# A change to a kernel

A Trainium2 kernel in Tile. Each change is traced through the code before it is run; then its result is given, and at the end why.

## The inputs

From the reference program:

~~~python
D_MODEL = 1024
BATCH = 1
SEQ = 512
DEPTH = 1
N_META = 16
ATTN_HEADS = 4
ATTN_DK = 64
ATTN_DV = 2 * ATTN_DK
ATTN_WIDTH = ATTN_HEADS * ATTN_DV
CONV_WIDTH = D_MODEL - ATTN_WIDTH
CONV_K = 3
MIX_WIDTH = ATTN_WIDTH + CONV_WIDTH
Q_COLS = ATTN_HEADS * 2 * ATTN_DK
K_COLS = Q_COLS
V_COLS = ATTN_WIDTH
IN_COLS = Q_COLS + K_COLS + V_COLS + 3 * CONV_WIDTH
Q_BLOCK = 128
REL_BUCKETS = 32
REL_MAX_DIST = 128
PEER_HEADS = 8
PEER_NKEYS = 128
PEER_N = PEER_NKEYS * PEER_NKEYS
PEER_DQ = 256
PEER_TOPK = 16
PEER_CHUNK = 256
DEEPNORM_ALPHA = (2 * DEPTH) ** 0.25
DEEPNORM_BETA = (8 * DEPTH) ** -0.25
LN_EPS = 1e-5
RMS_EPS = 1e-5
NEG_BIG = -1e30
kernel_name = "hymba_diffattn_shortconv_peer_deepnorm"
_first_inputs = setup_inputs
_narrow_inputs = setup_inputs
~~~

The reference program's inputs, by name, type and shape:

~~~text
x: float32 [1, 512, 1024]
meta_tokens: float32 [16, 1024]
ln_in_g: float32 [1024]
ln_in_b: float32 [1024]
rel_bias: float32 [32, 4]
w_in: float32 [1, 1024, 3072]
conv_w: float32 [1, 3, 512]
lambda_q1: float32 [1, 64]
lambda_k1: float32 [1, 64]
lambda_q2: float32 [1, 64]
lambda_k2: float32 [1, 64]
subln_g: float32 [1, 128]
w_out: float32 [1, 1024, 1024]
ln1_g: float32 [1, 1024]
ln1_b: float32 [1, 1024]
peer_w_q: float32 [1, 1024, 2048]
peer_sub_keys: float32 [1, 8, 2, 128, 128]
peer_u: float32 [1, 16384, 1024]
peer_v: float32 [1, 16384, 1024]
ln2_g: float32 [1, 1024]
ln2_b: float32 [1, 1024]
~~~

## The kernel

This version passes the check below.

~~~python
import math
from contextlib import ExitStack
import numpy as np
import concourse.bass as bass
import concourse.tile as tile
from concourse import mybir
F32 = mybir.dt.float32
F16 = mybir.dt.float16
I32 = mybir.dt.int32
U32 = mybir.dt.uint32
AF = mybir.ActivationFunctionType
OP = mybir.AluOpType
AX = mybir.AxisListType
P = 128
D = 1024
KT = D // P
NM = 16
T = 512
NT = T // P
L = NM + T
H = 4
DK = 64
PH = 8
NK = 128
K = 16
ALPHA = 2.0 ** 0.25
EPS = 1e-5
NEG = -1e30
LAM0 = 0.8 - 0.6 * math.exp(0.0)
WS = 256.0
GS = 64.0
RW = 655
NB = 32
DT = 3
TD = DT * P
CT = 32
TB = 16
LAG = 3
LATE = 4
GG = 4
NSP = 40
NR = 16
SIDE = 3.1
def _bcast(ap, n):
    return bass.AP(tensor=ap.tensor, offset=ap.offset, ap=[[0, P], [1, n]])
def build(tc, A, out):
    nc = tc.nc
    V, S, G, PE, SY = nc.vector, nc.scalar, nc.gpsimd, nc.tensor, nc.sync
    PSUM, DRAM = bass.MemoryType.PSUM, bass.MemoryType.DRAM
    st = ExitStack()
    per = st.enter_context(tc.tile_pool(name="per", bufs=1))
    small = st.enter_context(tc.tile_pool(name="small", bufs=4))
    dram = st.enter_context(tc.tile_pool(name="dram", bufs=1, space=DRAM))
    psA = st.enter_context(tc.tile_pool(name="psA", bufs=2, space=PSUM))
    ps_ = st.enter_context(ExitStack())
    psB = ps_.enter_context(tc.tile_pool(name="psB", bufs=6, space=PSUM))
    def bank(dt=F32):
        return psB.tile([P, 512 if dt == F32 else 1024], dt, name="b" if dt == F32 else "bh", tag="b")
    def bankA():
        return psA.tile([P, 512], F32, name="pa")
    x1 = [per.tile([P, D], F32, name=f"x1_{i}") for i in range(NT)]
    tTh = per.tile([P, KT, L], F16, name="tTh")
    tTl = per.tile([P, KT, L], F16, name="tTl")
    ident = per.tile([P, P], F16, name="ident")
    mhalf = per.tile([P, 1], F32, name="mhalf")
    V.memset(mhalf, -0.5)
    def rstd(var, n, eps, w=1):
        ve = small.tile([P, w], F32, name="ve")
        y = small.tile([P, w], F32, name="ry")
        t = small.tile([P, w], F32, name="rt")
        G.tensor_scalar(ve[:n], var, eps, None, op0=OP.add)
        G.tensor_tensor(y[:n], ve[:n], mhalf[:n].to_broadcast([n, w]), op=OP.pow)
        G.tensor_tensor(t[:n], y[:n], y[:n], op=OP.mult)
        G.tensor_tensor(t[:n], t[:n], ve[:n], op=OP.mult)
        G.tensor_scalar(t[:n], t[:n], -0.5, 1.5, op0=OP.mult, op1=OP.add)
        G.tensor_tensor(y[:n], y[:n], t[:n], op=OP.mult)
        return y
    def layer_norm(x, n, g, b, halves=None):
        stt = small.tile([P, 2, 6], F32, name="bst")
        mv = small.tile([P, 2], F32, name="bmv")
        for c in range(2):
            V.bn_stats(stt[:n, c, :], x[:n, c * 512:(c + 1) * 512])
        V.bn_aggr(mv[:n], stt[:n])
        r = rstd(mv[:n, 1:2], n, EPS)
        for c in range(2) if halves else (None,):
            cs = slice(0, D) if c is None else slice(c * 512, c * 512 + 512)
            y = x[:n, cs]
            V.scalar_tensor_tensor(y, y, mv[:n, 0:1], g[:n, cs], op0=OP.subtract, op1=OP.mult)
            V.scalar_tensor_tensor(y, y, r[:n], b[:n, cs], op0=OP.mult, op1=OP.add)
            if halves:
                halves(cs)
    def split(hi, lo, src, scale):
        S.activation(hi, src, AF.Copy, scale=scale)
        V.scalar_tensor_tensor(lo, src, scale, hi, op0=OP.mult, op1=OP.subtract)
    rw = ExitStack()
    wst = rw.enter_context(tc.tile_pool(name="wst", bufs=3, side="right"))
    def split_rows(x, n, pool):
        xh = pool.tile([P, D], F16, name="xh")
        xl = pool.tile([P, D], F16, name="xl")
        S.activation(xh[:n], x[:n], AF.Copy)
        V.tensor_tensor(xl[:n], x[:n], xh[:n], op=OP.subtract)
        return xh, xl
    def rows_to_T(xs, n, c0, dve=False):
        for s, d in zip(xs, (tTh, tTl)):
            p = bank(F16).rearrange("p (k t) -> p k t", k=KT)
            for k in range(KT):
                PE.transpose(p[:, k, :n], s[:n, k * P:(k + 1) * P], ident[:n, :n])
            (S.copy if d is tTh and not dve else V.tensor_copy)(d[:, :, c0:c0 + n], p[:, :, :n])
    def load_w(src, nb):
        wh = wst.tile([P, KT, 512], F16, name="wh")
        wl = wst.tile([P, KT, 512], F16, name="wl")
        for j in range(4):
            w = wst.tile([P, 2, 512], F32, name="w", bufs=4)
            s = slice(j * 2, j * 2 + 2)
            SY.dma_start(w, src[nb, :, s, :])
            split(wh[:, s, :], wl[:, s, :], w, WS)
        return wh, wl
    def mm3(o, lh, ll, rh, rl, nk, first=True, last=True):
        n = 0
        for k in range(nk):
            for a, b in ((lh, rh), (lh, rl), (ll, rh)):
                m = PE.matmul(o, a(k), b(k), start=first and n == 0, stop=last and n == 3 * nk - 1)
                n += 1
        return m
    def top16(o, oi, x, tmp):
        V.max(o[:, 0:8], x)
        V.max_index(oi[:, 0:8], o[:, 0:8], x)
        V.match_replace(out=tmp, in_to_replace=o[:, 0:8], in_values=x, imm_value=-3.0e38)
        V.max(o[:, 8:16], tmp)
        V.max_index(oi[:, 8:16], o[:, 8:16], tmp)
    with ExitStack() as s1:
        q = s1.enter_context(tc.tile_pool(name="q", bufs=1))
        lnv = [q.tile([P, D], F32, name=f"lnv{j}") for j in range(2)]
        xm = q.tile([NM, D], F32, name="xm", tag="gc")
        SY.dma_start(x1[0], A["x"][0:P, :])
        SY.dma_start(lnv[0], _bcast(A["ln_in_g"], D))
        SY.dma_start(lnv[1], _bcast(A["ln_in_b"], D))
        SY.dma_start(ident, A["ident"])
        SY.dma_start(x1[1], A["x"][P:2 * P, :])
        bias = [q.tile([P, L], F32, name=f"bias{h}") for h in range(H)]
        lam = q.tile([P, 1], F32, name="lam")
        ld = q.tile([P, 2], F32, name="ld")
        sg = q.tile([P, P], F32, name="sg")
        cw = q.tile([P, 4, 3], F32, name="cw")
        wk = s1.enter_context(tc.tile_pool(name="wk", bufs=2))
        lv = wk.tile([P, 4, DK], F32, name="lv", tag="y", bufs=1)
        qh = q.tile([P, H, T], F16, name="qh")
        ql = q.tile([P, H, T], F16, name="ql")
        kh = q.tile([P, H, L], F16, name="kh")
        kl = q.tile([P, H, L], F16, name="kl")
        vh = q.tile([P, NT, T], F16, name="vh")
        vl = q.tile([P, NT, T], F16, name="vl")
        vm = q.tile([P, H, 2, P], F16, name="vm")
        V.memset(vm, 0.0)
        mixh = q.tile([P, KT, T], F16, name="mixh")
        mixl = q.tile([P, KT, T], F16, name="mixl")
        gc = q.tile([P, 4, 2 + T], F32, name="gc", tag="gc")
        def projT(w, c, r0, r1):
            p = bank()
            cs = slice(c * P, (c + 1) * P)
            mm3(p[:, :r1 - r0], lambda k: w[0][:, k, cs], lambda k: w[1][:, k, cs],
                lambda k: tTh[:, k, r0:r1], lambda k: tTl[:, k, r0:r1], KT)
            return p[:, :r1 - r0]
        W = {}
        def tile_v(i):
            n = NM if i < 0 else P
            r0 = 0 if i < 0 else NM + i * P
            x = xm if i < 0 else x1[i]
            if i == 0:
                xh = wk.tile([P, D], F16, name="xh")
                xl = wk.tile([P, D], F16, name="xl")
                def half(cs):
                    S.activation(xh[:, cs], x[:, cs], AF.Copy)
                    V.tensor_tensor(xl[:, cs], x[:, cs], xh[:, cs], op=OP.subtract)
                layer_norm(x, n, *lnv, halves=half)
                rows_to_T((xh, xl), n, r0)
            else:
                layer_norm(x, n, *lnv)
                rows_to_T(split_rows(x, n, wk), n, r0)
            if "v" not in W:
                W["v"] = load_w(A["w_in"], 2)
                SY.dma_start(xm, A["meta_tokens"])
                for k in range(2, NT):
                    SY.dma_start(x1[k], A["x"][k * P:(k + 1) * P, :])
            wv = W["v"]
            a, b = tTh[:, :, r0:r0 + n], tTl[:, :, r0:r0 + n]
            if i < 0:
                a, b = (wk.tile([P, KT, P], F16, name=f"xrep{e}", tag=t) for e, t in enumerate(("xh", "xl")))
                for d, s in ((a, tTh), (b, tTl)):
                    S.copy(d.rearrange("p k (r t) -> p k r t", t=NM),
                           s[:, :, :NM].unsqueeze(2).to_broadcast([P, KT, P // NM, NM]))
            p = bank()
            mm3(p, lambda k: a[:, k, :], lambda k: b[:, k, :],
                lambda k: wv[0][:, k, :], lambda k: wv[1][:, k, :], KT)
            if i < 0:
                for m in range(2):
                    o = lambda r: vm[r, :, m, :]
                    f = lambda r: p[r].rearrange("p (h d) -> p h d", h=H)
                    r = slice(m * 64, m * 64 + 64)
                    S.activation(o(r), f(r), AF.Copy, scale=1.0 / WS)
                    r = slice(m * 64 + 32, m * 64 + 64)
                    V.scalar_tensor_tensor(o(r), f(r), 1.0 / WS, o(r), op0=OP.mult, op1=OP.subtract)
            else:
                split(vh[:, i, :], vl[:, i, :], p, 1.0 / WS)
        for i in range(NT):
            tile_v(i)
        wkk = load_w(A["w_in"], 1)
        oh = wk.tile([NB + 1, RW], F32, name="bkt", tag="lg")
        SY.dma_start(oh, A["bucket"])
        rb = wk.tile([NB + 1, H], F32, name="rb", bufs=1)
        V.memset(rb[NB:NB + 1, :], NEG)
        SY.dma_start(rb[:NB, :], A["rel_bias"])
        row = wk.tile([H, RW], F32, name="row", tag="lg")
        for c0, c1 in ((0, 512), (512, RW)):
            p = bank()
            PE.matmul(p[:H, :c1 - c0], rb, oh[:, c0:c1], start=True, stop=True)
            S.activation(row[:, c0:c1], p[:H, :c1 - c0], AF.Copy, scale=DK ** 0.5)
        drow = dram.tile([H, RW], F32, name="drow")
        scr = dram.tile([H, P, RW], F32, name="scr")
        S.dma_start(drow, row)
        dr, sk = drow[:, :], scr[:, :, :]
        G.dma_start(scr, bass.AP(tensor=dr.tensor, offset=dr.offset, ap=[[RW, H], [0, P], [1, RW]]))
        for h in range(H):
            G.dma_start(bias[h], bass.AP(tensor=sk.tensor, offset=sk.offset + h * P * RW + 127,
                                         ap=[[RW - 1, P], [1, L]]))
        for j, n in enumerate(("lambda_q1", "lambda_k1", "lambda_q2", "lambda_k2")):
            SY.dma_start(lv[:, j, :], _bcast(A[n], DK))
        SY.dma_start(sg, _bcast(A["subln_g"], P))
        SY.dma_start(cw, A["conv_w"])
        wq_ = load_w(A["w_in"], 0)
        for h in range(H):
            split(kh[:, h, NM:], kl[:, h, NM:], projT(wkk, h, NM, L), 1.0 / WS)
        tile_v(-1)
        for h in range(H):
            split(kh[:, h, :NM], kl[:, h, :NM], projT(wkk, h, 0, NM), 1.0 / WS)
        SY.dma_start(lnv[0], _bcast(A["ln1_g"], D))
        SY.dma_start(lnv[1], _bcast(A["ln1_b"], D))
        for i in range(NT):
            S.activation(x1[i], x1[i], AF.Copy, scale=ALPHA)
        for j in range(2):
            V.scalar_tensor_tensor(lv[:, 2 * j, :], lv[:, 2 * j, :], 1.0, lv[:, 2 * j + 1, :],
                                   op0=OP.mult, op1=OP.mult, accum_out=ld[:, j:j + 1])
        S.activation(ld, ld, AF.Exp)
        V.tensor_tensor(lam, ld[:, 0:1], ld[:, 1:2], op=OP.subtract)
        V.tensor_scalar(lam, lam, LAM0, None, op0=OP.add)
        V.tensor_scalar(sg, sg, 1.0 - LAM0, None, op0=OP.mult)
        for h in range(H):
            split(qh[:, h, :], ql[:, h, :], projT(wq_, h, NM, L), 1.0 / WS)
        def conv_gc(c):
            if c == 0:
                W["gc"] = load_w(A["w_in"], 4)
            S.activation(gc[:, c, :2], projT(W["gc"], c, NM - 2, NM), AF.Copy, scale=1.0 / WS)
            S.activation(gc[:, c, 2:], projT(W["gc"], c, NM, L), AF.Copy, scale=1.0 / WS)
        def conv_z(c):
            if c == 0:
                W["z"] = load_w(A["w_in"], 5)
            for s, r0, r1 in ((slice(0, 2), NM - 2, NM), (slice(2, 2 + T), NM, L)):
                V.scalar_tensor_tensor(gc[:, c, s], projT(W["z"], c, r0, r1), 1.0 / WS, gc[:, c, s],
                                       op0=OP.mult, op1=OP.mult)
        def conv_gb(c):
            if c == 0:
                W["gb"] = load_w(A["w_in"], 3)
            y = wk.tile([P, T], F32, name="y", bufs=1)
            V.tensor_scalar(y, gc[:, c, 2:], cw[:, c, 2:3], None, op0=OP.mult)
            V.scalar_tensor_tensor(y, gc[:, c, 1:1 + T], cw[:, c, 1:2], y, op0=OP.mult, op1=OP.add)
            V.scalar_tensor_tensor(y, gc[:, c, :T], cw[:, c, 0:1], y, op0=OP.mult, op1=OP.add)
            V.scalar_tensor_tensor(y, projT(W["gb"], c, NM, L), 1.0 / WS, y, op0=OP.mult, op1=OP.mult)
            S.activation(mixh[:, 4 + c, :], y, AF.Copy)
            V.tensor_tensor(mixl[:, 4 + c, :], y, mixh[:, 4 + c, :], op=OP.subtract)
        def out_proj(i, nb):
            for b in range(2):
                if ("wo", b) not in W:
                    W["wo", b] = load_w(A["w_out"], b)
            p = bank()
            w = W["wo", nb]
            ts = slice(i * P, (i + 1) * P)
            mm3(p, lambda k: mixh[:, k, ts], lambda k: mixl[:, k, ts],
                lambda k: w[0][:, k, :], lambda k: w[1][:, k, :], KT)
            c = slice(nb * 512, nb * 512 + 512)
            V.scalar_tensor_tensor(x1[i][:, c], p, 1.0 / WS, x1[i][:, c], op0=OP.mult, op1=OP.add)
            if nb == 1:
                layer_norm(x1[i], P, *lnv)
                W["x", i] = split_rows(x1[i], P, wk)
        def out_T(i):
            rows_to_T(W["x", i], P, NM + i * P, dve=i == NT - 1)
            if i:
                S.activation(x1[i], x1[i], AF.Copy, scale=ALPHA)
        pp_, pt_, o_ = {}, {}, {}
        def att_a(i, h):
            c0 = 384 - P * i
            w = NM + P * (i + 1)
            lg = wk.tile([P, 2, L], F32, name="lg")
            qs = slice(i * P, (i + 1) * P)
            nm = small.tile([P, 2], F32, name="nm")
            rs_ = [slice(m * DK, (m + 1) * DK) for m in range(2)]
            for f0 in range(0, w, 512):
                f1 = min(w, f0 + 512)
                ps = [bankA() if f0 == 0 else bank() for _ in range(2)]
                for e, (a, b) in enumerate(((qh, kh), (qh, kl), (ql, kh))):
                    for r, p in zip(rs_, ps):
                        PE.matmul(p[:, :f1 - f0], a[r, h, qs], b[r, h, f0:f1], start=e == 0, stop=e == 2)
                for m, p in enumerate(ps):
                    V.tensor_tensor_reduce(lg[:, m, f0:f1], p[:, :f1 - f0], bias[h][:, c0 + f0:c0 + f1],
                                           scale=-DK ** -0.5, scalar=nm[:, m:m + 1] if f0 else 3.0e38,
                                           op0=OP.add, op1=OP.min, accum_out=nm[:, m:m + 1])
            z = small.tile([P, 2], F32, name="z")
            for m in range(2):
                S.activation(lg[:, m, :w], lg[:, m, :w], AF.Exp, bias=nm[:, m:m + 1],
                             scale=-1.0, accum_out=z[:, m:m + 1])
            ph = wk.tile([P, 2, T], F16, name="ph", bufs=3)
            pl = wk.tile([P, 2, T], F16, name="pl")
            pm = wk.tile([P, 2, 2, 2, NM], F16, name="pm", bufs=3)
            lm = lg[:, :, :NM].unsqueeze(2).to_broadcast([P, 2, 2, NM])
            S.activation(pm[:, :, :, 0, :], lm, AF.Copy)
            V.tensor_tensor(pm[:, :, :, 1, :], lm, pm[:, :, :, 0, :], op=OP.subtract)
            S.activation(ph[:, :, :w - NM], lg[:, :, NM:w], AF.Copy)
            V.tensor_tensor(pl[:, :, :w - NM], lg[:, :, NM:w], ph[:, :, :w - NM], op=OP.subtract)
            pp_[i, h] = ph, pl, pm, z
        def att_t(i, h):
            nb = i + 1
            ph, pl, pm, z = pp_.pop((i, h))
            pT = wk.tile([P, 2, 2, NT, P], F16, name="pT")
            pTm = wk.tile([P, P], F16, name="pTm")
            for a, s in enumerate((ph, pl)):
                t = bank(F16).rearrange("p (m b t) -> p m b t", m=2, b=4)
                for m in range(2):
                    for b in range(nb):
                        PE.transpose(t[:, m, b, :], s[:, m, b * P:(b + 1) * P], ident)
                (S.copy if a == 0 else V.tensor_copy)(pT[:, a, :, :nb, :], t[:, :, :nb, :])
            tm = bank(F16)
            PE.transpose(tm[:, :P], pm.rearrange("p m r a t -> p (m r a t)"), ident)
            S.copy(pTm, tm[:, :P])
            pt_[i, h] = pT, pTm, z
        def att_b(i, h):
            nb = i + 1
            pT, pTm, z = pt_.pop((i, h))
            po = bank()
            hs = slice(h * P, (h + 1) * P)
            for m in range(2):
                o = po[:, m * P:(m + 1) * P]
                PE.matmul(o, pTm, vm[:, h, m, :], start=True, stop=False)
                mm3(o, lambda k: pT[:, 0, m, k, :], lambda k: pT[:, 1, m, k, :],
                    lambda k: vh[:, k, hs], lambda k: vl[:, k, hs], nb, first=False)
            if h == 0:
                o_[i] = (wk.tile([P, H, P], F32, name="o0"), small.tile([P, H], F32, name="ss"))
            o0, ss = o_[i]
            rz = small.tile([P, 2], F32, name="rz")
            V.reciprocal(rz, z)
            V.tensor_tensor(rz[:, 1:2], rz[:, 1:2], lam, op=OP.mult)
            o1 = wk.tile([P, P], F32, name="o1")
            S.activation(o1, po[:, P:2 * P], AF.Copy, scale=rz[:, 1:2])
            V.scalar_tensor_tensor(o0[:, h, :], po[:, :P], rz[:, 0:1], o1, op0=OP.mult, op1=OP.subtract)
            S.activation(o1, o0[:, h, :], AF.Square, scale=P ** -0.5, accum_out=ss[:, h:h + 1])
        def att_c(i):
            o0, ss = o_.pop(i)
            r = rstd(ss, P, EPS, H)
            for h in range(H):
                V.scalar_tensor_tensor(o0[:, h, :], o0[:, h, :], r[:, h:h + 1], sg, op0=OP.mult, op1=OP.mult)
            oh_ = wk.tile([P, 2, H, P], F16, name="ohl", tag="y", bufs=1)
            S.activation(oh_[:, 0], o0, AF.Copy)
            V.tensor_tensor(oh_[:, 1], o0, oh_[:, 0], op=OP.subtract)
            t = bank(F16).rearrange("p (a h t) -> p a h t", a=2, h=H)
            for a in range(2):
                for h in range(H):
                    PE.transpose(t[:, a, h, :], oh_[:, a, h, :], ident)
            S.copy(mixh[:, :H, i * P:(i + 1) * P], t[:, 0])
            V.tensor_copy(mixl[:, :H, i * P:(i + 1) * P], t[:, 1])
        units = [(i, h) for i in range(NT) for h in range(H)]
        conv = [(f, c) for f in (conv_gc, conv_z, conv_gb) for c in range(4)]
        fill = [conv[2 * n:2 * n + 2] for n in range(4)] + [[c] for c in conv[8:]]
        fill += [[(out_proj, 0, 0)], [(out_proj, 0, 1)], [(out_proj, 1, 0)],
                 [(out_proj, 1, 1), (out_T, 0)], [(out_T, 1)], [(out_proj, 2, 0)], [(out_proj, 2, 1)], []]
        wqs = {}
        att_a(*units[0])
        att_a(*units[1])
        for n, u in enumerate(units):
            if n + 2 < len(units):
                att_a(*units[n + 2])
            att_t(*u)
            for f, *args in fill[n]:
                f(*args)
            if n == 10:
                wqs[0] = load_w(A["w_q"], 0)
            att_b(*u)
            if n % H == 0 and n:
                att_c(n // H - 1)
        pq0 = [None] * 4
        def pq_mm(w, pq, r0, r1, cc=range(4)):
            for c in cc:
                if pq[c] is None:
                    pq[c] = bank()
                cs = slice(c * P, (c + 1) * P)
                mm3(pq[c][:, r0:r1], lambda k: w[0][:, k, cs], lambda k: w[1][:, k, cs],
                    lambda k: tTh[:, k, NM + r0:NM + r1], lambda k: tTl[:, k, NM + r0:NM + r1], KT)
        out_T(2)
        pq_mm(wqs[0], pq0, 0, 384, (0, 1))
        att_c(NT - 1)
        out_proj(3, 0)
        out_proj(3, 1)
        pq_mm(wqs[0], pq0, 0, 384, (2, 3))
        out_T(NT - 1)
        pq_mm(wqs[0], pq0, 384, 512)
    per2 = st.enter_context(tc.tile_pool(name="per2", bufs=1))
    iot = per2.tile([P, NK], F16, name="iot", tag="g0")
    SY.dma_start(iot, A["iota"])
    svt = per2.tile([P, NT, PH, 2, K], F32, name="svt", tag="g1")
    sv = [svt[:, i] for i in range(NT)]
    iv = [per2.tile([P, PH, 2, K], U32, name=f"iv{i}") for i in range(NT)]
    gscr = dram.tile([P, NK // GG, DT * (P // CT), GG * CT], F32, name="gscr")
    ascr = dram.tile([NK, P, TD], F32, name="ascr")
    i16 = per2.tile([P, K, K], F16, name="i16")
    SY.dma_start(i16, A["iota16"])
    idx = per2.tile([P, P], I32, name="idx")
    gat = per2.tile([P, P], F32, name="gat")
    gact = per2.tile([P, P], F32, name="gact")
    acc = per2.tile([P, D], F32, name="acc")
    up = st.enter_context(tc.tile_pool(name="up", bufs=2))
    actp = st.enter_context(tc.tile_pool(name="actp", bufs=NR))
    lastu = [None]
    apair = [None]
    UHL = {}
    def u_load(n1):
        uf = up.tile([P, KT, NK], F32, name="uf", bufs=5)
        SY.dma_start(uf, A["uT"][n1])
        uh = up.tile([P, KT, NK], F16, name="uh", bufs=3)
        ul = up.tile([P, KT, NK], F16, name="ul", bufs=3)
        split(uh, ul, uf, WS)
        UHL[n1] = uh, ul
    def u_prod(n1):
        if n1 not in UHL:
            u_load(n1)
        uh, ul = UHL.pop(n1)
        p = bankA()
        lastu[0] = mm3(p[:, :TD], lambda k: uh[:, k, :], lambda k: ul[:, k, :],
                       lambda k: tTh[:, k, NM + P:], lambda k: tTl[:, k, NM + P:], KT)
        if n1 % 2 == 0:
            apair[0] = actp.tile([P, 2, TD], F32, name="act", bufs=NR // 2)
        a = apair[0][:, n1 % 2, :]
        S.activation(a, p[:, :TD], AF.Gelu, scale=1.0 / WS)
        return a
    ACT = {}
    def u_first(n1):
        if n1 not in UHL:
            u_load(n1)
        if n1 + 1 < NSP + NR:
            u_load(n1 + 1)
        ACT[n1] = u_prod(n1)
        if n1 < NSP:
            del ACT[n1]
            if n1 % 2:
                G.dma_start(ascr[n1 - 1:n1 + 1].rearrange("n p t -> p n t"), apair[0])
    FIRST = []
    with ExitStack() as s5:
        kp = s5.enter_context(tc.tile_pool(name="kp", bufs=1, side="right"))
        keyh = kp.tile([P, PH, 2, NK], F16, name="keyh")
        keyl = kp.tile([P, PH, 2, NK], F16, name="keyl")
        for hf in range(4):
            kf = kp.tile([P, 2, 2, NK], F32, name="kf")
            SY.dma_start(kf, A["keysT"][:, 2 * hf:2 * hf + 2])
            split(keyh[:, 2 * hf:2 * hf + 2], keyl[:, 2 * hf:2 * hf + 2], kf, WS)
        def pq_head(h):
            nb, hh = divmod(h, 2)
            if hh == 0 and nb < 3:
                wqs[nb + 1] = load_w(A["w_q"], nb + 1)
            if nb == 0:
                return pq0[2 * hh:2 * hh + 2]
            pq = [None] * 4
            pq_mm(wqs[nb], pq, 0, 512, (2 * hh, 2 * hh + 1))
            return pq[2 * hh:2 * hh + 2]
        nxt = pq_head(0)
        for h in range(PH):
            pq = nxt
            pqh = kp.tile([P, 2, T], F16, name="pqh", bufs=2)
            pql = kp.tile([P, 2, T], F16, name="pql", bufs=2)
            for j in range(2):
                split(pqh[:, j, :], pql[:, j, :], pq[j], 1.0 / WS)
            if h + 1 < PH:
                nxt = pq_head(h + 1)
            todo = []
            for i in range(NT):
                ts = slice(i * P, (i + 1) * P)
                p = bankA()
                for j in range(2):
                    mm3(p[:, j * NK:(j + 1) * NK], lambda k: pqh[:, j, ts], lambda k: pql[:, j, ts],
                        lambda k: keyh[:, h, j, :], lambda k: keyl[:, h, j, :], 1)
                sc = kp.tile([P, 2, NK], F32, name="sc", bufs=8)
                S.activation(sc, p[:, :2 * NK].rearrange("p (j n) -> p j n", j=2), AF.Copy,
                             scale=1.0 / WS)
                todo.append((i, sc))
            for n, (i, sc) in enumerate(todo):
                if (h, n) in ((6, 0), (6, 3), (7, 2)):
                    u_first(len(FIRST))
                    FIRST.append(0)
                s2 = kp.tile([P, 2, NK], F32, name="s2", bufs=2)
                for j in range(2):
                    top16(sv[i][:, h, j], iv[i][:, h, j], sc[:, j], s2[:, j])
    rw.close()
    gw = st.enter_context(tc.tile_pool(name="gw", bufs=LAG))
    tk = ExitStack()
    tkp = tk.enter_context(tc.tile_pool(name="tkp", bufs=1, side="right"))
    NC_ = 80
    def finish_topk(i):
        cand = tkp.tile([P, PH, NC_], F32, name="cand")
        c2 = tkp.tile([P, PH, NC_], F32, name="c2", tag="soh")
        a_, b_ = sv[i][:, :, 0, :], sv[i][:, :, 1, :]
        V.tensor_tensor(cand[:, :, :16], a_[:, :, 0:1].to_broadcast([P, PH, 16]), b_, op=OP.add)
        V.tensor_tensor(cand[:, :, 16:72].rearrange("p h (a b) -> p h a b", a=7),
                        a_[:, :, 1:8].unsqueeze(3).to_broadcast([P, PH, 7, 8]),
                        b_[:, :, 0:8].unsqueeze(2).to_broadcast([P, PH, 7, 8]), op=OP.add)
        V.tensor_tensor(cand[:, :, 72:], a_[:, :, 8:], b_[:, :, 0:1].to_broadcast([P, PH, 8]), op=OP.add)
        sc = tkp.tile([P, PH, K], F32, name="tsc")
        ci = tkp.tile([P, PH, K], U32, name="tci")
        for h in range(PH):
            top16(sc[:, h], ci[:, h], cand[:, h], c2[:, h])
            if h % 4 == 3:
                yield 3.0
        t = [tkp.tile([P, PH, K], U32, name=f"ti{j}") for j in range(2)]
        fs = tkp.tile([P, 4, PH, K], F32, name="tf", tag="cand")
        f = [fs[:, j] for j in range(4)]
        V.tensor_scalar(t[0], ci, 3, None, op0=OP.logical_shift_right)
        V.tensor_scalar(t[1], ci, 7, None, op0=OP.bitwise_and)
        V.tensor_copy(f[0], t[0])
        V.tensor_copy(f[1], t[1])
        V.scalar_tensor_tensor(f[2], f[0], 9.0, f[1], op0=OP.is_equal, op1=OP.mult)
        V.tensor_tensor(f[1], f[1], f[2], op=OP.subtract)
        V.tensor_scalar(f[3], f[0], 1.0, 8.0, op0=OP.is_equal, op1=OP.mult)
        ab = tkp.tile([P, 2, PH, K], F16, name="ab")
        V.tensor_tensor(ab[:, 1], f[1], f[3], op=OP.add)
        V.tensor_scalar(f[0], f[0], -1.0, 0.0, op0=OP.add, op1=OP.max)
        V.tensor_tensor(ab[:, 0], f[0], f[2], op=OP.add)
        ivh = tkp.tile([P, 2, PH, K, 2], F16, name="ivh")
        for j in range(2):
            V.tensor_copy(ivh[:, j], iv[i][:, :, j, :].unsqueeze(3).to_broadcast([P, PH, K, 2]))
        yield 2.0
        sel = [tkp.tile([P, PH, K], F16, name=f"sel{j}") for j in range(2)]
        for j in range(2):
            o = tkp.tile([P, PH, K, K], F16, name="soh", tag="soh")
            V.tensor_tensor(o, ab[:, j].unsqueeze(2).to_broadcast([P, PH, K, K]),
                            i16.unsqueeze(1).to_broadcast([P, PH, K, K]), op=OP.is_equal)
            o2 = o.rearrange("p h a (m e) -> p (h a) m e", e=2)
            V.tensor_tensor(o2, o2, ivh[:, j].rearrange("p h a e -> p (h a) e").unsqueeze(2)
                            .to_broadcast([P, PH * K, K // 2, 2]), op=OP.mult)
            for m in (8, 4, 2):
                V.tensor_tensor(o[:, :, :m, :], o[:, :, :m, :], o[:, :, m:2 * m, :], op=OP.add)
            V.tensor_tensor(sel[j], o[:, :, 0, :], o[:, :, 1, :], op=OP.add)
            yield 2.6
        d = tkp.tile([P, PH, K], F32, name="td")
        V.tensor_tensor(d, sc, sc[:, :, 0:1].to_broadcast([P, PH, K]), op=OP.subtract)
        S.activation(d, d, AF.Exp)
        z = tkp.tile([P, PH], F32, name="tz")
        V.tensor_reduce(z, d, axis=AX.X, op=OP.add)
        V.reciprocal(z, z)
        V.tensor_tensor(d, d, z.unsqueeze(2).to_broadcast([P, PH, K]), op=OP.mult)
        fl = lambda x: x.rearrange("p h k -> p (h k)")
        if i == 0:
            V.tensor_copy(gat, fl(d))
            V.scalar_tensor_tensor(fl(f[0]), fl(sel[0]), float(NK), fl(sel[1]), op0=OP.mult, op1=OP.add)
            V.tensor_copy(idx, fl(f[0]))
            yield 1.2
            return
        gh = tkp.tile([P, 2, P], F16, name="gh")
        S.activation(gh[:, 0, :], fl(d), AF.Copy, scale=GS)
        V.scalar_tensor_tensor(gh[:, 1, :], fl(d), GS, gh[:, 0, :], op0=OP.mult, op1=OP.subtract)
        yield 4.2 if i == 1 else 1.2
        p = bank(F16)
        for j, s in enumerate((fl(sel[0]), fl(sel[1]), gh[:, 0, :], gh[:, 1, :])):
            with tc.issue_after(lastu[0].ins):
                PE.transpose(p[:, j * P:(j + 1) * P], s, ident)
        gT = tkp.tile([P, 4, P, 2], F16, name="gT", bufs=2)
        S.copy(gT, p[:, :4 * P].rearrange("p (a b) -> p a b", a=4).unsqueeze(3).to_broadcast([P, 4, P, 2]))
        yield 1.2
        pairs = lambda x: x.rearrange("p t (m e) -> p t m e", e=2)
        mid = lambda x: x.unsqueeze(2).to_broadcast([P, TB, NK // 2, 2])
        row = iot.unsqueeze(1).to_broadcast([P, TB, NK]).rearrange("p t (m e) -> p t m e", e=2)
        stg = None
        prev = []
        def expand(o1, rh, rl, stg, b0):
            for t0 in range(0, TB, 4):
                pg = bank()
                for tt in range(4):
                    for r, fl_ in ((rh, True), (rl, False)):
                        PE.matmul(pg[:, tt * NK:(tt + 1) * NK], r[:, t0 + tt, :], o1[:, t0 + tt, :],
                                  start=fl_, stop=not fl_)
                S.copy(stg[:, :, b0 + t0:b0 + t0 + 4].rearrange("p n t -> p t n"),
                       pg.rearrange("p (t n) -> p t n", t=4))
        def flush():
            c, b0, o1, rh, rl, stg = prev.pop(0)
            with tc.issue_after(lastu[0].ins):
                expand(o1, rh, rl, stg, b0)
            if b0 + TB == CT:
                G.dma_start(gscr[:, :, (i - 1) * (P // CT) + c, :], stg.rearrange("p (g j) t -> p g (j t)", j=GG))
        for c in range(P // CT):
            for b0 in range(0, CT, TB):
                if b0 == 0:
                    stg = tkp.tile([P, NK, CT], F32, name="stg", bufs=2)
                ts = slice(c * CT + b0, c * CT + b0 + TB)
                o1 = tkp.tile([P, TB, NK], F16, name="oh1", bufs=2)
                o2 = tkp.tile([P, TB, NK], F16, name="oh2")
                rh = tkp.tile([P, TB, NK], F16, name="rh", bufs=2)
                rl = tkp.tile([P, TB, NK], F16, name="rl", bufs=2)
                V.tensor_tensor(pairs(o2), row, mid(gT[:, 1, ts]), op=OP.is_equal)
                V.tensor_tensor(pairs(o1), row, mid(gT[:, 0, ts]), op=OP.is_equal)
                V.tensor_tensor(pairs(rh), pairs(o2), mid(gT[:, 2, ts]), op=OP.mult)
                V.tensor_tensor(pairs(rl), pairs(o2), mid(gT[:, 3, ts]), op=OP.mult)
                yield 3.2
                if len(prev) == 1:
                    flush()
                prev.append((c, b0, o1, rh, rl, stg))
        while prev:
            yield 2.5 if i < NT - 1 else 0.5
            flush()
    pend = []
    issued = [0]
    def g_issue():
        j = issued[0]
        if j == P:
            return
        issued[0] += 1
        uv = gw.tile([P, 2 * D], F32, name="grow")
        G.indirect_dma_start(out=uv, out_offset=None, in_=A["peer_uv"],
                             in_offset=bass.IndirectOffsetOnAxis(ap=idx[:, j:j + 1], axis=0))
        pend.append((j, uv))
    def g_dot():
        j, uv = pend[0]
        c = gact[:, j:j + 1]
        V.scalar_tensor_tensor(uv[:, :D], uv[:, :D], 1.0, x1[0], op0=OP.mult, op1=OP.mult, accum_out=c)
        S.activation(c, c, AF.Gelu)
        S.activation(c, c, AF.Copy, scale=gat[:, j:j + 1])
    def g_acc():
        j, uv = pend.pop(0)
        c = gact[:, j:j + 1]
        if j == 0:
            V.tensor_scalar(acc, uv[:, D:], c, None, op0=OP.mult)
        else:
            V.scalar_tensor_tensor(acc, uv[:, D:], c, acc, op0=OP.mult, op1=OP.add)
        return j == P - 1
    turn = [0]
    def g_step(mv):
        last = False
        with tc.issue_after(mv.ins):
            if turn[0] % 2 == 0:
                g_dot()
            else:
                last = g_acc()
                g_issue()
        turn[0] += 1
        return last
    def side_work():
        for i in (1, 2, 3, 0):
            yield from finish_topk(i)
    side = side_work()
    budget = 0.0
    for n1 in range(3, NSP + NR):
        u_first(n1)
        budget += SIDE
        while budget > 0:
            c = next(side, None)
            if c is None:
                break
            budget -= c
    for _ in side:
        pass
    for _ in range(LAG):
        g_issue()
    tk.close()
    ps_.close()
    psO = st.enter_context(tc.tile_pool(name="psO", bufs=1, space=PSUM))
    vp = st.enter_context(tc.tile_pool(name="vp", bufs=2, side="right"))
    po = [[psO.tile([P, 512], F32, name=f"po{i}{c}") for c in range(2)] for i in range(DT)]
    gb2 = [per2.tile([P, D], F32, name=f"ln2{j}", tag=f"g{j}") for j in range(2)]
    SY.dma_start(gb2[0], _bcast(A["ln2_g"], D))
    SY.dma_start(gb2[1], _bcast(A["ln2_b"], D))
    nsg, nrg = NSP // GG, NR // GG
    sp = list(range(nsg))
    rs = list(range(nsg, nsg + nrg))
    di = list(range(nsg + nrg, NK // GG))
    order = []
    while sp or rs or di:
        for l, n in ((rs, 1), (di, 2), (sp, 1)):
            for _ in range(n):
                if l:
                    order.append(l.pop(0))
    wgt = lambda g: 0.7 if g < nsg else 1.0 if g < nsg + nrg else 2.6
    tot = sum(wgt(g) for g in order)
    gbud = -5.0
    def finish(i):
        x = x1[i]
        bs = small.tile([P, 2, 6], F32, name="bst")
        mv = small.tile([P, 2], F32, name="bmv")
        for c in range(2):
            cs = slice(c * 512, c * 512 + 512)
            V.scalar_tensor_tensor(x[:, cs], po[i - 1][c], 1.0 / (WS * GS), x[:, cs],
                                   op0=OP.mult, op1=OP.add)
            V.bn_stats(bs[:, c, :], x[:, cs])
        V.bn_aggr(mv, bs)
        r = rstd(mv[:, 1:2], P, EPS)
        mr = small.tile([P, 1], F32, name="mr")
        V.scalar_tensor_tensor(mr, mv[:, 0:1], -1.0, r, op0=OP.mult, op1=OP.mult)
        for c in range(2):
            cs = slice(c * 512, c * 512 + 512)
            if c == 0 or i < NT - 1:
                S.activation(x[:, cs], x[:, cs], AF.Identity, bias=mr, scale=r)
            else:
                V.tensor_scalar(x[:, cs], x[:, cs], r, mr, op0=OP.mult, op1=OP.add)
        for c in (1, 0):
            cs = slice(c * 512, c * 512 + 512)
            V.tensor_tensor(x[:, cs], x[:, cs], gb2[0][:, cs], op=OP.mult)
            (V if c and i == NT - 1 else G).tensor_tensor(x[:, cs], x[:, cs], gb2[1][:, cs], op=OP.add)
            SY.dma_start(out[i * P:(i + 1) * P, cs], x[:, cs])
    seq = [g * GG + j for g in order for j in range(GG)]
    late = []
    GR, AL = {}, {}
    def load_g(gi):
        g = order[gi]
        GR[g] = vp.tile([P, DT * (P // CT), GG, CT], F32, name="gr")
        SY.dma_start(GR[g].rearrange("p c n t -> p (c n t)"), gscr[:, g].rearrange("p c m -> p (c m)"))
    def prep(k):
        n1 = seq[k]
        g, j = divmod(n1, GG)
        if n1 < NSP:
            if j % 2 == 0:
                AL[n1] = vp.tile([P, 2, TD], F32, name="aload")
                SY.dma_start(AL[n1], ascr[n1:n1 + 2].rearrange("n p t -> p n t"))
            ACT[n1] = AL[n1 - j % 2][:, j % 2, :]
        elif n1 >= NSP + NR:
            ACT[n1] = u_prod(n1)
    for n1 in [n for n in seq if n >= NSP + NR][:2]:
        u_load(n1)
    load_g(0)
    prep(0)
    for k, n1 in enumerate(seq):
        g, j = divmod(n1, GG)
        if j == 1 and k + GG < NK:
            load_g(k // GG + 1)
        if k + 1 < NK:
            prep(k + 1)
        a = ACT.pop(n1)
        vf = vp.tile([P, D], F32, name="vf", bufs=5)
        SY.dma_start(vf, A["vL"][n1])
        vh = vp.tile([P, D], F16, name="pvh", bufs=LATE)
        vl = vp.tile([P, D], F16, name="pvl", bufs=LATE)
        w = vp.tile([P, TD], F32, name="w")
        wh = vp.tile([P, TD], F16, name="wwh", bufs=LATE)
        wl = vp.tile([P, TD], F16, name="wwl", bufs=LATE)
        mv = V.tensor_tensor(w.rearrange("p (c t) -> p c t", t=CT), a.rearrange("p (c t) -> p c t", t=CT),
                             GR[g][:, :, j, :], op=OP.mult)
        S.activation(wh, w, AF.Copy)
        split(vh, vl, vf, WS)
        V.tensor_tensor(wl, w, wh, op=OP.subtract)
        if k < NK - LATE:
            for x, y, f in ((wh, vh, True), (wh, vl, False), (wl, vh, False)):
                for i in range(DT):
                    ts = slice(i * P, (i + 1) * P)
                    for c in range(2):
                        PE.matmul(po[i][c], x[:, ts], y[:, c * 512:(c + 1) * 512],
                                  start=f and k == 0, stop=False)
        else:
            late.append((wh, wl, vh, vl))
        gbud += (2 * P + 2) / (tot * GG * 0.975) * wgt(g)
        while gbud >= 1:
            gbud -= 1
            if g_step(mv):
                gbud = -1e9
                V.scalar_tensor_tensor(x1[0], x1[0], ALPHA, acc, op0=OP.mult, op1=OP.add)
                layer_norm(x1[0], P, *gb2)
                SY.dma_start(out[0:P, :], x1[0])
    for i in range(DT):
        ts = slice(i * P, (i + 1) * P)
        for c in range(2):
            for k, (wh, wl, vh, vl) in enumerate(late):
                for x, y, l in ((wh, vh, False), (wh, vl, False), (wl, vh, True)):
                    PE.matmul(po[i][c], x[:, ts], y[:, c * 512:(c + 1) * 512],
                              start=False, stop=l and k == len(late) - 1)
        finish(i + 1)
    assert gbud < -1e6
    st.close()
def layout(inp):
    f = lambda n: np.asarray(inp[n])
    a = {}
    a["x"] = f("x")[0]
    a["meta_tokens"] = f("meta_tokens")
    for n in ("ln_in_g", "ln_in_b", "rel_bias"):
        a[n] = f(n)
    for n in ("ln1_g", "ln1_b", "ln2_g", "ln2_b", "subln_g", "lambda_q1", "lambda_k1",
              "lambda_q2", "lambda_k2"):
        a[n] = f(n)[0]
    blk = lambda w: w.reshape(KT, P, -1, 512).transpose(2, 1, 0, 3)
    a["w_in"] = blk(f("w_in")[0])
    a["w_out"] = blk(f("w_out")[0])
    a["conv_w"] = f("conv_w")[0].reshape(3, 4, P).transpose(2, 1, 0)
    a["w_q"] = blk(f("peer_w_q")[0])
    a["keysT"] = f("peer_sub_keys")[0].transpose(3, 0, 1, 2)
    u, v = f("peer_u")[0], f("peer_v")[0]
    a["peer_uv"] = np.concatenate([u, v], axis=1)
    a["uT"] = u.reshape(NK, NK, KT, P).transpose(0, 3, 2, 1)
    a["vL"] = v.reshape(NK, NK, D)
    a["iota"] = np.broadcast_to(np.arange(NK, dtype=np.float16), (P, NK))
    a["iota16"] = np.broadcast_to(np.arange(K, dtype=np.float16)[:, None], (P, K, K))
    a["ident"] = np.eye(P, dtype=np.float16)
    d = 527 - np.arange(RW)
    n = np.maximum(d, 0)
    lg = 16 + (np.log(np.maximum(n, 1).astype(np.float32) / np.float32(16))
               / np.float32(math.log(8)) * np.float32(16)).astype(np.int32)
    bk = np.where(n < 16, n, np.minimum(lg, NB - 1))
    oh = np.zeros((NB + 1, RW), np.float32)
    oh[bk, np.arange(RW)] = d >= 0
    oh[NB] = d < 0
    a["bucket"] = oh
    return {k: np.ascontiguousarray(v) for k, v in a.items()}
def kernel(**inputs):
    import concourse.bacc as _bacc
    from concourse.bass_utils import run_bass_kernel_spmd as _run
    nc = _bacc.Bacc("TRN2", target_bir_lowering=False, num_devices=1)
    arrays = layout(inputs)
    aps = {k: nc.dram_tensor(k, a.shape, mybir.dt.from_np(a.dtype), kind="ExternalInput").ap()
           for k, a in arrays.items()}
    out = nc.dram_tensor("out_0_dram", (T, D), F32, kind="ExternalOutput").ap()
    with tile.TileContext(nc) as tc:
        build(tc, aps, out)
    r = _run(nc, [arrays], core_ids=[0])
    return r.results[0]["out_0_dram"].reshape(1, T, D)
~~~

## The check

Each version is built for the chip and then run in the instruction-level simulator with its race detector on. The run must end, and the outputs must be finite and agree with the reference within bounds. A version can fail by a data race, a semaphore race, a deadlock, NaN or inf, wrong values, a read of memory that it has not written, or a refusal by the build. The simulator fills memory that was never written with NaN and refuses most reads of bytes that still belong to an earlier tile. Tile gives a tile its slot at its first write; tiles of one tag take their slots in the order in which the code first writes them, while other ready work may be reordered; a deadlock over slots is found when the kernel is built. The race detector takes semaphore waits and drains, with what follows from them, as order. Queue order serves between TensorE's matmuls and transposes, except in the row-tile case below; on another engine it does not order a compute instruction's write after an earlier compute instruction's read, whatever the distance. It also counts as data races, when nothing orders them, two engines on one PSUM bank and 32-partition quadrant, reads included; two matmuls from different row tiles of one tiling mode into one bank and quadrant; and two Pool instructions in which different Q7 cores both read or both write the same 16 partitions, the cores being counted from each operand's start partition. A wait on an engine's compute instruction covers its earlier compute instructions. Most reads of SBUF or PSUM bytes last written under another tensor's name are refused, padding included.

## Change 1, to the kernel above

~~~diff
--- before.py
+++ after.py
@@ -38,8 +38,8 @@
 LAG = 3
 LATE = 4
 GG = 4
-NSP = 40
-NR = 16
+NSP = 44
+NR = 12
 SIDE = 3.1
 def _bcast(ap, n):
     return bass.AP(tensor=ap.tensor, offset=ap.offset, ap=[[0, P], [1, n]])
@@ -394,11 +394,13 @@
                     lambda k: tTh[:, k, NM + r0:NM + r1], lambda k: tTl[:, k, NM + r0:NM + r1], KT)
         out_T(2)
         pq_mm(wqs[0], pq0, 0, 384, (0, 1))
-        att_c(NT - 1)
-        out_proj(3, 0)
-        out_proj(3, 1)
+        with tc.high_priority():
+            att_c(NT - 1)
+            out_proj(3, 0)
+            out_proj(3, 1)
         pq_mm(wqs[0], pq0, 0, 384, (2, 3))
-        out_T(NT - 1)
+        with tc.high_priority():
+            out_T(NT - 1)
         pq_mm(wqs[0], pq0, 384, 512)
     per2 = st.enter_context(tc.tile_pool(name="per2", bufs=1))
     iot = per2.tile([P, NK], F16, name="iot", tag="g0")
@@ -415,7 +417,7 @@
     gact = per2.tile([P, P], F32, name="gact")
     acc = per2.tile([P, D], F32, name="acc")
     up = st.enter_context(tc.tile_pool(name="up", bufs=2))
-    actp = st.enter_context(tc.tile_pool(name="actp", bufs=NR))
+    actp = st.enter_context(tc.tile_pool(name="actp", bufs=NR + 4))
     lastu = [None]
     apair = [None]
     UHL = {}
@@ -434,7 +436,7 @@
         lastu[0] = mm3(p[:, :TD], lambda k: uh[:, k, :], lambda k: ul[:, k, :],
                        lambda k: tTh[:, k, NM + P:], lambda k: tTl[:, k, NM + P:], KT)
         if n1 % 2 == 0:
-            apair[0] = actp.tile([P, 2, TD], F32, name="act", bufs=NR // 2)
+            apair[0] = actp.tile([P, 2, TD], F32, name="act", bufs=NR // 2 + 2)
         a = apair[0][:, n1 % 2, :]
         S.activation(a, p[:, :TD], AF.Gelu, scale=1.0 / WS)
         return a
@@ -674,7 +676,7 @@
     sp = list(range(nsg))
     rs = list(range(nsg, nsg + nrg))
     di = list(range(nsg + nrg, NK // GG))
-    order = []
+    order = [di.pop(0)]
     while sp or rs or di:
         for l, n in ((rs, 1), (di, 2), (sp, 1)):
             for _ in range(n):
~~~

### Trace

**Step 1. Hunks.**
- `NSP = 44`, `NR = 12`: where activations spill to `ascr` and how many stay in SBUF. Derived: `nsg` 11, `nrg` 3, `di` still starting at 14.
- `tc.high_priority()` around `att_c(NT - 1)`, `out_proj(3, 0)`, `out_proj(3, 1)`, then around `out_T(NT - 1)`: scheduling priority; PSUM tag `b`, wk tags `y`, `xh`, `xl`, small tags, columns of `tTh`/`tTl`, `mixh`/`mixl`.
- `actp` default `bufs=NR + 4`, and tag `act` `bufs=NR // 2 + 2`.
- `order = [di.pop(0)]`: the group sequence starts with a group computed on the spot.

**Step 2. Constants and space.** `NSP + NR` was 56 and is 56, so `range(3, NSP + NR)` still gives 53 trips, and `u_load(n1 + 1)` still stops at 55. The tag `act` had 16 // 2 = 8 slots; now 12 // 2 + 2 = 8. The pool default is 12 + 4 = 16, as before. No byte is added in SBUF.

**Step 3. Spill boundary.** Is each activation of `n1 < 44` written to `ascr` before `prep` loads it? `if n1 < NSP: del ACT[n1]` and on odd n1 `G.dma_start(ascr[n1 - 1:n1 + 1]...)`. First pair 0,1; middle 20,21; last 42,43. As 44 is even, no pair straddles the boundary. `prep` loads `ascr[n1:n1 + 2]` for even j, and group 10 holds 40..43. `ascr` has NK rows and is a Tile DRAM tile, so the SY load waits for the Pool DMA's semaphore. Values 44..55 stay in `ACT`, and groups 11, 12, 13 are exactly `rs`. Every row read is written.

**Step 4. The order list.** `di` = 14..31. The list starts [14]; round 1 adds 11, 15, 16, 0; round 2 adds 12, 17, 18, 1; round 3 adds 13, 19, 20, 2; then 21, 22, 3; up to 29, 30, 7; then 31, 8; then 9; then 10. Count: 1 + 3 + 17 + 11 = 32, each group once. `seq` has 128 entries, and `load_g(k // GG + 1)` runs at j == 1 only while k + 4 < 128, so its largest index is 31.

**Step 5. Slots of `act`: can a tile wait on one released only later?** After `u_first(55)`, pairs 44/45 to 54/55 are live: six slots. The other two belong to spilled pairs, released by their DMAs. `prep(0)` calls `u_prod(56)`, the seventh slot; `prep(2)` writes pair 58/59, the eighth. Trips k=0..3 consume 56..59, so both are released. Trips k=4..7 consume group 11 and free two more. `prep(8)`, run at k=7, opens pair 60/61: four pairs of groups 12 and 13 are live plus 46/47, five of eight. Group 16 reuses freed slots before group 12 is consumed.

A strict rotation would be different: pair 64/65 is pair 32, and slot 32 mod 8 = 0 would be that of pair 24 (48/49), consumed only in group 12. Does the allocator rotate? Tile allocates from a free pool of released slots. The old order is consistent with that: pair 60/61 there would have rotated onto 44/45, not yet consumed. With a pool, the peak is eight, at k=2..3. Every wanted slot is released by instructions earlier in code order, so no cycle forms.

**Step 6. First trip being a `di` group.** The list `[n for n in seq if n >= NSP + NR][:2]` is 56, 57, both loaded before `prep(0)`. `u_prod(56)` pops `UHL[56]`; `prep(1)` pops 57; `prep(2)` loads 58 inside `u_prod`. `uh`/`ul` have 3 slots, `uf` 5, and each is released by the product. `load_g(0)` fills `GR[14]` from `gscr`, whose writes were all flushed by `for _ in side`. For k=0, `start=f and k == 0` gives one start in each of the six `po` banks: `wh,vh` comes first, then `wh,vl` and `wl,vh` accumulate. That start clears the bank's bits before anything has accumulated, as the Trainium skill's PSUM page requires of a group's first matmul. `late` takes the last four k, now group 10, with LATE slots per tag.

**Step 7. Do 256 gather steps still complete?** `tot` = 11·0.7 + 3·1.0 + 18·2.6 = 57.5. The rate per unit weight is 258/(57.5·4·0.975) = 1.1505. The whole sum is 264.6, minus 5 gives 259.6. A group of weight 0.7 adds 3.22, so the cumulative value before group 10 is 256.39 and one trip earlier 255.58. The 256th step comes at the last trip of group 9. `g_step` then returns True, `gbud = -1e9`, and the final assert holds. At the start: -5 + 2·2.991 = 0.98, no step; k=2 reaches 3.97 and runs dot, accumulate plus issue, dot. Three rows were issued beforehand (`LAG`), so `pend[0]` exists; `gw` has three slots and `g_acc` pops before `g_issue`. The `issue_after(mv.ins)` edges point back to an already traced instruction.

**Step 8. Tail loads.** Groups 8, 9, 10 follow each other, so `aload` pairs come at every second trip. With two slots, a new pair is opened at `prep(k + 1)` while only the preceding pair is in use. Nothing starves.

**Step 9. Priority: PSUM slots.** At that point pq0[0], pq0[1] are held; `att_c` takes one bank, each `out_proj` one, then pq0[2], pq0[3], then two for `out_T(3)`. Held for long: four of six; transients need at most two at a time in code order. First writes within a tag keep code order, so raising priority cannot let a later tile take the bank of an earlier one. `wst` holds `wo0`, `wo1`, `wq0`; `load_w(A["w_q"], 1)` comes later and waits only on `out_proj(3, 0)`.

**Step 10. Priority: data order.** `out_T(3)` writes columns 400..527 of `tTh`; the pq reads of `r0=0, r1=384` cover 16..399, while `pq_mm(..., 384, 512)` reads 400..527 and is tracked read-after-write. Could the 384:512 start clear the bits of an open 0:384 group in one bank? Both groups have normal priority, the 0:384 one precedes in code and is ready earlier, and same-bank pairs within the tile are tracked in TensorE queue order. A later start leaves data intact, per that PSUM page. Transposes interposed inside a pq0[2] group go to other banks, so they clear only their own bits. Old columns of `tTh` were last read by `conv_gb`, a tracked write-after-read.

`tc.high_priority()` itself is not defined in the printed lines; it is taken as a scheduler setting, adding no operand.

**Step 11. Weighing.** No fault was found. The riskiest new access is the write of pair 58/59 by `S.activation(a, ...)` into the last `act` slot with six pairs retained; it is closed by `bufs=NR // 2 + 2` and the spill DMA that releases that slot. The remaining risk lies in the priority context and its slot ordering. The forecast is that the version passes.

Verdict before the run: it passes the check (chance of passing: 87 in 100).

### Result

The version passed the check. It also gave the right result on a Trainium2 chip.

## Why change 1 passed

A near version deadlocked:

~~~text
DeadlockException: Deadlock detected!
Tile grow_8062 (needed by I-8065, InstDMACopy from kernel.py::622) is waiting for a slot of tag 'grow' (without tag= or offset=, a tile's tag is its name) of pool 'gw' (bufs=3); all of that tag's slots are held by grow_7804, grow_7808, grow_7812.
Tile gr_8150 (needed by I-8151, InstDMACopy from kernel.py::718) is waiting for a slot of tag 'gr' (without tag= or offset=, a tile's tag is its name) of pool 'vp' (bufs=2); all of that tag's slots are held by gr_7846, gr_7931.
[cut]
~~~

From that version to this one:

~~~diff
--- before.py
+++ after.py
@@ -39,6 +39,6 @@
 LATE = 4
 GG = 4
-NSP = 40
-NR = 16
+NSP = 44
+NR = 12
 SIDE = 3.1
 def _bcast(ap, n):
@@ -418,5 +418,5 @@
     acc = per2.tile([P, D], F32, name="acc")
     up = st.enter_context(tc.tile_pool(name="up", bufs=2))
-    actp = st.enter_context(tc.tile_pool(name="actp", bufs=NR))
+    actp = st.enter_context(tc.tile_pool(name="actp", bufs=NR + 4))
     lastu = [None]
     apair = [None]
@@ -437,5 +437,5 @@
                        lambda k: tTh[:, k, NM + P:], lambda k: tTl[:, k, NM + P:], KT)
         if n1 % 2 == 0:
-            apair[0] = actp.tile([P, 2, TD], F32, name="act", bufs=NR // 2)
+            apair[0] = actp.tile([P, 2, TD], F32, name="act", bufs=NR // 2 + 2)
         a = apair[0][:, n1 % 2, :]
         S.activation(a, p[:, :TD], AF.Gelu, scale=1.0 / WS)
~~~

The easiest place to break is the first group. `order = [di.pop(0)]` makes group 14 run before any kept activation is consumed, so `u_prod(56)` needs a free `act` slot at once, and `u_prod(58)`, called while 57 is still unread, asks for a second. With `NR = 12`, pairs 44/45 to 54/55 hold six slots, and `bufs=NR // 2 + 2` gives eight: exactly two remain once the spill DMAs release them. Group 11 follows and frees two more before group 15.

The near version has the same `order = [di.pop(0)]` but `NR = 16` and `bufs=NR // 2`. Pairs 40/41 to 54/55 hold all eight slots, and group 10, which would free the first, comes after group 14. The activation for 56 can never get a slot.

The printed message names `grow` held by three tiles and `gr` held by two. The `act` entry, if any, is likely in the cut part; the printed waits follow, since `mv` reads the first `gr` tile and the gather steps are queued behind `mv`, which needs the blocked activation. The rule, from the check's text and the message: a slot wait met only by work that must itself come after the blocked work is a build deadlock. Here group 10's multiplies write tiles of tag `w`, whose order puts them after group 14's.

The unchanged kernel was protected by its order, which began with a kept group (10).

The trace in hindsight. The forecast was right. Step 5 decided it: six kept pairs, eight slots, and group 14 taking the remaining two. One count there is false: "the peak is eight, at k=2..3". `prep(2)` runs in trip k=1, while 57 is still unread, so eight is reached at k=1; in k=2..3 only the six kept pairs and 58/59 are live, seven. The conclusion stands. Step 6 also errs in saying that `uf` is released by the product: `uf` is read only in `split`, so the split releases it, and only `uh` and `ul` wait for the product.

Step 5 rested partly on a guess that slots come from a free pool. The pass agrees: strict rotation would put pair 64/65 on 48/49's slot before group 12 reads it. Step 10 took `tc.high_priority()`, whose definition is not printed, as a scheduler setting; the pass settles that doubt for this version.

To carry over. When a loop order is changed so that newly computed tiles precede the consumption of kept ones, count the kept tiles plus the new ones needed before the first kept tile is read, and compare with the tag's `bufs`.
